# A change to a kernel

A Trainium2 kernel in raw Bass. Each change is traced through the code before it is run; then its result is given, and at the end why.

## The inputs

From the reference program:

~~~python
D_MODEL = 1024
BATCH = 1
SEQ = 128
DEPTH = 1
DEC_BATCH = 1
DEC_SEQ = 256
PAST_LEN = 128
GRID_W = 64
HEAD_DIM = 64
ATTN_HEADS = 8
KV_HEADS = 2
GQA_GROUP = ATTN_HEADS // KV_HEADS
ATTN_WIDTH = ATTN_HEADS * HEAD_DIM
KV_WIDTH = KV_HEADS * HEAD_DIM
ATTN_IN = ATTN_WIDTH + 2 * KV_WIDTH
ATTN_SCALE = HEAD_DIM ** -0.5
Q_BLOCK = 128
ROPE_THETA = 10000.0
ROPE_HALF = HEAD_DIM // 2
ROPE_FREQS = ROPE_HALF // 2
RWKV_HEAD = 64
RWKV_HEADS = 8
RWKV_WIDTH = RWKV_HEADS * RWKV_HEAD
DECAY_RANK = 64
ICLR_RANK = 64
GATE_RANK = 128
RWKV_SIZES = (RWKV_WIDTH, RWKV_WIDTH, RWKV_WIDTH, DECAY_RANK, DECAY_RANK, ICLR_RANK, ICLR_RANK, GATE_RANK)
RWKV_IN = 3 * RWKV_WIDTH + 2 * DECAY_RANK + 2 * ICLR_RANK + GATE_RANK
D_IN = ATTN_IN + RWKV_IN
MIX_WIDTH = ATTN_WIDTH + RWKV_WIDTH
DECAY_SCALE = 0.606531
GN_EPS = 64e-5
N_EXPERTS = 64
TOP_K = 6
N_GROUPS = 8
TOPK_GROUPS = 4
EXPERT_FF = 256
SHARED_FF = 256
ROUTED_SCALE = 2.5
EPS = 1e-6
f32 = jnp.float32
~~~

The reference program's inputs, by name, type and shape:

~~~text
x_prompt: float32 [1, 128, 1024]
x_sample: float32 [1, 256, 1024]
c: float32 [1, 1024]
cache_k: float32 [1, 1, 128, 2, 64]
cache_v: float32 [1, 1, 128, 2, 64]
state_rwkv: float32 [1, 1, 2, 8, 64, 64]
c_ctx: float32 [1024]
w_ada: float32 [1, 1024, 6144]
b_ada: float32 [1, 6144]
g_pre_mix: float32 [1, 1024]
g_post_mix: float32 [1, 1024]
g_pre_ffn: float32 [1, 1024]
g_post_ffn: float32 [1, 1024]
w_in: float32 [1, 1024, 2688]
w_out: float32 [1, 1024, 1024]
q_gain: float32 [1, 64]
k_gain: float32 [1, 64]
mu_prev: float32 [1, 1920]
mu_next: float32 [1, 1920]
decay_w0: float32 [1, 2, 512]
decay_w2: float32 [1, 2, 64, 512]
iclr_a0: float32 [1, 2, 512]
iclr_a2: float32 [1, 2, 64, 512]
gate_g2: float32 [1, 128, 512]
k_k: float32 [1, 512]
k_a: float32 [1, 512]
r_k: float32 [1, 8, 64]
lnx_g: float32 [1, 512]
lnx_b: float32 [1, 512]
router_w: float32 [1, 1024, 64]
router_b: float32 [1, 64]
expert_wg: float32 [1, 64, 1024, 256]
expert_wu: float32 [1, 64, 1024, 256]
expert_wd: float32 [1, 64, 256, 1024]
shared_wg: float32 [1, 1024, 256]
shared_wu: float32 [1, 1024, 256]
shared_wd: float32 [1, 256, 1024]
~~~

## The kernel

This version passes the check below. Parts that the changes do not touch are left out, as marked.

~~~python
from contextlib import ExitStack
import numpy as np
import concourse.bass as bass
from concourse import mybir
F32 = mybir.dt.float32
I32 = mybir.dt.int32
U32 = mybir.dt.uint32
ALU = mybir.AluOpType
ACT = mybir.ActivationFunctionType
AX = mybir.AxisListType
P = 128
D = 1024
KC = D // P
TT = 3
T = TT * P
# ... lines 16 to 23 left out
E_N = 64
TOP_K = 6
# ... lines 26 to 28 left out
N_STATIC, N_SINGLE = 4, 12
N_PAIR = (E_N - N_SINGLE) // 2
N_UNIT = N_SINGLE + N_PAIR
OVER = P * N_UNIT
N_LIST = OVER + T * E_N
NSLOT = 5
def unit_order():
# ... lines 36 to 45 left out
    out, at = [], 0
# ... lines 47 to 50 left out
UNITS = unit_order()
LOADS = [(n, r) for n, (_, ranks, _) in enumerate(UNITS) for r in ranks]
STEPS = [("S", 0), ("S", 1), ("S", 2)] + [("E", m) for m in range(N_UNIT)]
N_STEP = len(STEPS)
STEP_OF = {m: n for n, (kind, m) in enumerate(STEPS) if kind == "E"}
S_LAST = STEPS.index(("S", 2))
PARTS = (slice(0, 640), slice(640, D))
DV, PV = PARTS
# ... lines 59 to 64 left out
def offsets(parts):
    out, at = {}, 0
# ... lines 67 to 70 left out
OFF_C, N_C = offsets(CONSTS)
OFF_E, N_E = offsets(EARLY)
def constant_arrays():
# ... lines 74 to 116 left out
    hs = np.zeros((P, 9, 18))
# ... lines 118 to 136 left out
def turn_read(key):
    kind, i = key
# ... lines 139 to 151 left out
BLOCKS = ((0, 1, 2), (0, 2, 1))
BANK = {("L", 0): 2, ("LT", 0): 4, ("MT", 0): 0, ("RB", 0): 6, ("RK", 0): 2,
# ... lines 154 to 159 left out
def program(nc, A, O):
    ctx = ExitStack()
    with ctx:
# ... lines 163 to 165 left out
        def sem(name):
            if name not in names:
                names[name] = ctx.enter_context(nc.semaphore(name))
            return names[name]
        ps = ctx.enter_context(nc.psum_tensor("ps", [P, 8, 512], F32))
        const = sb("const", N_C)
# ... lines 172 to 174 left out
        adarow = sb("adarow", 2 * 1024)
# ... lines 176 to 183 left out
        def ar(at, n):
            return arena[:, at:at + n]
        def sm(at, n=1):
            return small[:, at:at + n]
        w2d, w2a, g2 = (early[:, N_E + 512 * i:N_E + 512 * i + 512] for i in range(3))
        res = early[:, 0:3 * D].rearrange("p (t n) -> p t n", t=TT)
# ... lines 190 to 199 left out
        LT = [ar(2048 + 1024 * d, 1024).rearrange("p (u t) -> p u t", u=8) for d in range(2)]
        Y = [ar(4096 + 1024 * d, 512).rearrange("p (j h t) -> p j h t", j=4, h=2) for d in range(2)]
        MT = [ar(6144 + 1024 * d, 1024).rearrange("p (u t) -> p u t", u=8) for d in range(2)]
        RB = [ar(8192 + 1024 * d, 1024).rearrange("p (u t) -> p u t", u=8) for d in range(2)]
        RK = [ar(10240 + 1024 * d, 1024).rearrange("p (u t) -> p u t", u=8) for d in range(2)]
# ... lines 205 to 216 left out
        NRING = 6
# ... lines 218 to 233 left out
        woA = [ar(at, D) for at in (20528, 16944, R4 + 7296, R4 + 8320)]
        woR = [ar(at, D) for at in (R4, R4 + D, R4 + 2 * D, R4 + 5760)]
# ... lines 236 to 240 left out
        gbon = adarow[:, 0:1536].rearrange("p (t n) -> p t n", t=TT)
# ... lines 242 to 255 left out
        zero = sm(684).to_broadcast([P, P])
        mod_d = nc.dram_tensor("mod_scratch", [2, 6 * D], F32).ap()
        h2_d = nc.dram_tensor("h2_scratch", [T, D], F32).ap()
        slot_at = [21552, 6144, 0, 12288, 27696]
        slot13 = [ar(s, 4096) for s in slot_at]
        slotd = [ar(s + 4096, 2048) for s in slot_at]
# ... lines 262 to 265 left out
        xg = [adarow[:, 0:D], adarow[:, D:2 * D], ar(37936, D), ar(40368, D)]
        xgT = [ar(18480 + D * i, D).rearrange("p (c t) -> p c t", c=KC) for i in range(2)]
        yb = [ar(20528, D), modrow[:, 0:D]]
        fscr = ar(12288, D)
        ysh = ar(R4, 3072).rearrange("p (t n) -> p t n", t=TT)
# ... lines 271 to 274 left out
        lists = ar(43040, 4 * N_UNIT).bitcast(I32).rearrange("p (u w) -> p u w", w=4)
        slist = ar(41816, 4 * N_STATIC).bitcast(I32).rearrange("p (u w) -> p u w", w=4)
        olist = ar(39600, 768).bitcast(I32).rearrange("p (b e w) -> p b e w", b=3, e=E_N)
        def te(at):
            return ar(at, 192).rearrange("p (t e) -> p t e", t=TT)
        oht = ar(39600, 384).rearrange("p (k e) -> p k e", k=TOP_K)
# ... lines 281 to 286 left out
        p1 = ar(41112, TT * N_STATIC).rearrange("p (t s) -> p t s", t=TT)
        tcnt = ar(41124, N_STATIC)
# ... lines 289 to 294 left out
        flagc = ar(41840, 1)
        flagi = ar(41841, 1)[0:1, :].bitcast(I32)
        ix = ar(41844, 4).bitcast(I32)
        sel = ar(41872, 1152).rearrange("p (t k e) -> p t k e", t=TT, k=TOP_K)
        onehot = [ar(41872 + P * i, P) for i in range(9)] + [ar(39600 + P * i, P) for i in range(3)]
        iota1, iota = sm(300, P), sm(428, E_N)
# ... lines 301 to 308 stand in the diff
            return early[0:parts, 3072 + at:3072 + at + n]
        ranks_c = rk(0, 66)
# ... lines 311 to 316 stand in the diff
        list_d = nc.dram_tensor("slot_lists", [N_LIST, 4], I32).ap()
        def cc(at, n=1):
            return col[:, at:at + n]
        def lanes(ap):
            return ap.unsqueeze(1).unsqueeze(1).to_broadcast([P, 2, 4, ap.shape[1]])
        def unit_list(m):
            return slist[:, m, :] if m < N_STATIC else lists[:, UNITS[m][0], :]
# ... lines 324 to 331 left out
        def _(sp):
            sp.dma_start(sm(16, 16), A["cvec"]).then_inc(sem("d_cvec"), 16)
            def ada(k):
                if k >= KC:
                    sp.wait_ge(sem("ada_in"), k - 2)
                elif k >= NRING:
                    sp.wait_ge(sem("ada_in"), k - NRING + 1)
                sp.dma_start(ring[k], A["w_ada"][k]).then_inc(sem(f"d_big{k % NRING}"), 16)
# ... lines 340 to 347 left out
            sp.dma_start(const[:, :], A["c_main"]).then_inc(sem("d_const"), 16)
# ... lines 349 to 361 left out
            for g in range(2):
                sp.dma_start(adarow[:, g * 1024:(g + 1) * 1024], A["adarows"][g]).then_inc(sem("d_rows"), 16)
# ... lines 364 to 370 left out
            sp.wait_ge(sem("zero"), 3)
# ... lines 372 to 376 left out
            for t in range(TT):
                sp.dma_start(res[:, t, :], A["x"][t * P:(t + 1) * P, :]).then_inc(sem("d_mb"), 16)
            for i, n in enumerate(("lnx_g", "lnx_b")):
                sp.dma_start(lnx[:, i, :], A[n].partition_broadcast(P)).then_inc(sem("d_early"), 16)
# ... lines 381 to 385 left out
            sp.dma_start(rbias, A["router_b"].partition_broadcast(P)).then_inc(sem("d_route"), 16)
# ... lines 387 to 400 left out
            for a, sec in enumerate((2, 4, 3)):
                for s in range(2):
                    sp.dma_start(MB[:, a, s, :], mod_d[s, sec * D:(sec + 1) * D].partition_broadcast(P)
                                 ).then_inc(sem("d_mb"), 16)
            sp.dma_start(slot13[4], A["shared13"]).then_inc(sem("d_shared"), 16)
            sp.dma_start(slotd[4], A["shared_wd"]).then_inc(sem("d_shared"), 16)
            def load_13(j, e):
                k = j % NSLOT
                if j >= NSLOT:
                    sp.wait_ge(sem("gu_ps"), STEP_OF[LOADS[j - NSLOT][0]] + 1)
                sp.dma_start(slot13[k], A["w13"][e]).then_inc(sem(f"d_w13{k}"), 16)
            def load_d(j, e):
                k = j % NSLOT
                if j >= NSLOT:
                    sp.wait_ge(sem("dn_ps"), STEP_OF[LOADS[j - NSLOT][0]] + 1)
                sp.dma_start(slotd[k], A["wd"][e]).then_inc(sem(f"d_wd{k}"), 16)
            def load_expert(j, e):
                load_13(j, e)
                load_d(j, e)
# ... lines 420 to 423 left out
                sp.dma_start(h2_d[t * P:(t + 1) * P, :], h2[:, t, :]).then_inc(sem("d_h2"), 16)
            load_expert(2, 2)
            sp.wait_ge(sem("gu_ps"), S_LAST + 1)
            sp.wait_ge(sem("d_h2"), 48)
            load_expert(3, 3)
            sp.wait_ge(sem("rank"), 6)
# ... lines 430 to 446 stand in the diff
                sp.wait_ge(sem("dn_ps"), N_STEP)
                for b in range(3):
                    with sp.Fori(0, E_N) as e:
                        sp.dma_start(slot13[0], A["w13"][e]).then_inc(sem("d_ov"), 16)
# ... lines 451 to 457 stand in the diff
                for hf in range(2):
                    n = slice(hf * TOP_K * D // 2, (hf + 1) * TOP_K * D // 2)
                    sp.dma_start(yk[t][:, n], src[:, n]).then_inc(sem(f"d_big{2 * t + hf}"), 16)
            for t in range(TT):
                for i, n in enumerate(PARTS):
                    sp.wait_ge(sem("fin"), 2 * t + i + 1)
                    sp.dma_start(O["y"][t * P:(t + 1) * P, n], res[:, t, n]).then_inc(sem("d_out"), 16)
            sp.wait_ge(sem("d_out"), 16 * 12)
        @block.gpsimd
        def _(pool):
            pool.memset(sm(684), 0.0).then_inc(sem("zero"), 1)
            pool.memset(csil.rearrange("p c m -> p (c m)"), 0.0).then_inc(sem("csil"), 1)
            def store_mod(g):
                pool.wait_ge(sem("mod_ev"), g)
                for i in range(4):
                    n = 4 * g + i
                    pool.dma_start(mod_d[:, n * 512:(n + 1) * 512],
# ... lines 475 to 515 left out
            for d in range(2):
                pool.memset(SD[d], 0.0).then_inc(sem("zero"), 1)
            pool.wait_ge(sem("mod_st"), 128)
            pool.dma_start(list_d, A["c_list"]).then_inc(sem("d_list"), 16)
# ... lines 520 to 534 left out
            for b in range(3):
                pool.memset(xg[b], 0.0).then_inc(sem("zero"), 1)
            pool.wait_ge(sem("zero"), 6)
            pool.wait_ge(sem("d_h2"), 48)
            pool.wait_ge(sem("slist"), 2)
            last_token, last_row = T - 1, T * TOP_K - 1
            def gather(n):
                if n >= 4:
                    pool.wait_ge(sem("xt2"), n - 3)
                pool.indirect_dma_start(out=xg[n % 4], out_offset=None, in_=h2_d,
                                        in_offset=bass.IndirectOffsetOnAxis(ap=unit_list(n)[:, 1:2], axis=0),
                                        bounds_check=last_token, oob_is_err=False).then_inc(sem(f"d_xg{n % 4}"), 16)
            def scatter(n):
                pool.wait_ge(sem("yv"), STEP_OF[n] + 1)
                pool.wait_ge(sem("ya"), STEP_OF[n] + 1)
                pool.indirect_dma_start(out=yk_d,
                                        out_offset=bass.IndirectOffsetOnAxis(ap=unit_list(n)[:, 0:1], axis=0),
                                        in_=yb[n % 2], in_offset=None, bounds_check=last_row,
                                        oob_is_err=False).then_inc(sem(f"d_sc{n % 2}"), 16)
            gather(0)
            gather(1)
            gather(2)
            pool.wait_ge(sem("d_list"), 16)
            for t in range(TT):
                pool.wait_ge(sem("route"), 4 + t)
                for k in range(t * TOP_K, (t + 1) * TOP_K):
                    pool.indirect_dma_start(out=list_d,
                                            out_offset=bass.IndirectOffsetOnAxis(ap=desti[:, k:k + 1], axis=0),
                                            in_=rec[:, k, :], in_offset=None, bounds_check=N_LIST - 1,
                                            oob_is_err=False).then_inc(sem("d_list"), 16)
# ... lines 565 to 586 stand in the diff
                        pool.tensor_copy(ix, olist[:, b, bass.ds(e, 1), :].rearrange("p e w -> p (e w)")
                                         ).then_inc(sem("over"), 1)
                        pool.wait_ge(sem("d_h2"), 48)
                        pool.wait_ge(sem("over"), n * 11 + 1)
                        pool.sem_inc(sem("go"), 1)
                        pool.indirect_dma_start(out=xg[0], out_offset=None, in_=h2_d,
                                                in_offset=bass.IndirectOffsetOnAxis(ap=ix[:, 1:2], axis=0),
                                                bounds_check=last_token, oob_is_err=False).then_inc(sem("d_ovx"), 16)
                        pool.wait_ge(sem("d_list"), 16 * (TT * TOP_K + 2))
                        pool.wait_ge(sem("over"), n * 11 + 10)
                        pool.sem_inc(sem("go"), 1)
                        pool.indirect_dma_start(out=yk_d, out_offset=bass.IndirectOffsetOnAxis(ap=ix[:, 0:1], axis=0),
                                                in_=yb[0], in_offset=None, bounds_check=last_row,
                                                oob_is_err=False).then_inc(sem("d_ovx"), 16)
                        pool.wait_ge(sem("d_ovx"), (n + 1) * 32)
                        pool.sem_inc(sem("over"), 1)
            pool.sem_inc(sem("scat"), 1)
        @block.scalar
        def _(act):
            n_own = [0]
            def own(ins):
                n_own[0] += 1
                ins.then_inc(sem("act_own"), 1)
                act.wait_ge(sem("act_own"), n_own[0])
# ... lines 611 to 621 left out
            act.activation(rstd, ss, ACT.Sqrt, scale=1.0 / D, bias=cst("eps")).then_inc(sem("ss"), 1)
            act.wait_ge(sem("moda"), 3)
            for t in range(TT):
                act.wait_ge(sem("xt_ps"), 2 * t + 2)
                for c in range(4, 8):
                    ins = act.activation(hT[:, c, t * P:(t + 1) * P], ps[:, 3 + 2 * t, (c - 4) * P:(c - 3) * P],
                                         ACT.Identity, scale=Acol[:, min(t, 1), c:c + 1],
                                         bias=mcol[:, 0, min(t, 1), c:c + 1])
                ins.then_inc(sem("ht_act"), 1)
            def z(i):
                act.wait_ge(sem("z_ps"), i + 1)
                b = ps[:, TURN_BANK["z", i], 0:T]
                if i < I_W - 1:
                    ins = act.activation(raw[:, i, :], b, ACT.Copy)
                elif i < I_W:
                    ins = act.activation(vown.rearrange("p a t -> p (a t)"), b, ACT.Copy)
# ... lines 638 to 645 left out
                else:
                    j = Z_ORDER[z_place(i)[2]]
                    ins = act.activation(zs[:, j, :], b, ACT.Copy, scale=c1[:, j:j + 1])
                ins.then_inc(sem("z_act"), 1)
            def norm_root(bank, n):
                act.wait_ge(sem("nrm"), n)
                act.activation(rs18, ps[0:18, bank, 0:T], ACT.Sqrt, scale=cst("nscale")[0:18, :],
                               bias=cst("nbias")[0:18, :]).then_inc(sem("nrm"), 1)
            def exponents(n):
# ... lines 655 to 658 left out
                for e, i in enumerate(heads):
                    at = i // 2 * P if n < 2 else 0
                    o = e * nk * P
                    act.activation(Pb[:, o:o + nk * P], ps[:, 1 + i % 2, at:at + nk * P], ACT.Exp,
                                   bias=nmx[:, e:e + 1], accum_out=rsum[:, e:e + 1]).then_inc(sem("ex"), 1)
            def probs_t(n):
# ... lines 665 to 667 left out
                act.activation(PTb[:, 0:512], ps[:, 3, :], ACT.Copy).then_inc(sem("pt_ev"), 1)
                if n >= 2:
                    act.activation(PTb[:, 512:768], ps[:, 4, 0:256], ACT.Copy).then_inc(sem("pt_ev"), 1)
            def decays(dj):
                act.wait_ge(sem("cs"), dj + 1)
                act.activation(Ebuf[:, dj], Ibuf[:, dj], ACT.Exp, scale=-DECAY_SCALE)
                act.activation(Ibuf[:, dj], Ibuf[:, dj], ACT.Exp, scale=DECAY_SCALE).then_inc(sem("ei"), 1)
# ... lines 675 to 691 left out
            act.activation(kown, ps[:, 2, 0:P], ACT.Copy).then_inc(sem("kown"), 1)
            act.activation(kall[:, P:2 * P], ps[:, 2, P:2 * P], ACT.Copy).then_inc(sem("kown"), 1)
# ... lines 694 to 697 left out
            for kv in range(2):
                act.wait_ge(sem("dup_ps"), kv + 1)
                act.activation(kdup[:, kv, :], ps[:, 3 + kv, :], ACT.Copy).then_inc(sem("kown"), 1)
# ... lines 701 to 725 left out
            for j in range(4):
                act.activation(sqB[:, j, :], zs[:, 4 + j, :], ACT.Square, scale=cc(C_KK + j)).then_inc(sem("sq"), 1)
# ... lines 728 to 761 left out
            for p in range(3):
                for d in range(2):
                    for par in range(2):
                        act.wait_ge(sem("lt_ps"), 4 * p + 2 * d + par + 1)
                        act.activation(LT[d][:, 4 * par:4 * par + 4, :].rearrange("p u t -> p (u t)"),
                                       ps[:, BANK["LT", d] + par, :], ACT.Copy).then_inc(sem("lt_ev"), 1)
                    for par in range(2):
                        act.wait_ge(sem("rk_ps"), 4 * p + 2 * d + par + 1)
                        act.activation(RK[d][:, 4 * par:4 * par + 4, :].rearrange("p u t -> p (u t)"),
                                       ps[:, BANK["RK", d] + par, :], ACT.Copy).then_inc(sem("rk_ev"), 1)
                for l in range(len(LEVELS) + 1):
# ... lines 773 to 781 left out
                    if p < 2 and l < 4:
# ... lines 783 to 786 left out
                        act.activation(bktok[d][:, 4 * h:4 * h + 4, :].rearrange("p a t -> p (a t)"),
                                       ps[:, 2 + l % 2, :], ACT.Copy).then_inc(sem("bk_ev"), 1)
# ... lines 789 to 794 left out
                for k in range(2):
                    for d in range(2):
                        h = d if k == 0 else 1 - d
                        act.wait_ge(sem("w_ps"), 4 * p + 2 * k + d + 1)
                        act.activation(Ws[d][:, :, h, :], ps[:, 6 + d, :].rearrange("p (j h v) -> p j h v", j=4, h=2)[:, :, h, :],
                                       ACT.Copy, scale=-1.0).then_inc(sem("w_ev"), 1)
# ... lines 801 to 807 left out
            for t in range(TT):
                act.wait_ge(sem("rw_ps"), t + 1)
                act.activation(rwT[:, :, t * P:(t + 1) * P], ps[:, 6 + t % 2, :].rearrange("p (a t) -> p a t", a=4),
                               ACT.Copy).then_inc(sem("rw_ev"), 1)
            def y_first(t):
# ... lines 813 to 819 left out
                act.activation(ry[:, t:t + 1], ssy[:, t:t + 1], ACT.Sqrt, scale=1.0 / D, bias=cst("eps")
                               ).then_inc(sem("yrt"), 1)
            def y_second(t):
                act.wait_ge(sem("x1"), t + 1)
                if t:
                    act.wait_ge(sem("xsq"), t)
                act.activation(h2[:, t, :], res[:, t, :], ACT.Square, accum_out=ssx[:, t:t + 1]).then_inc(sem("xsq"), 1)
                act.wait_ge(sem("xsq"), t + 1)
                act.activation(rx[:, t:t + 1], ssx[:, t:t + 1], ACT.Sqrt, scale=1.0 / D, bias=cst("eps")
                               ).then_inc(sem("xrt"), 1)
            def h2_t(t):
                for hf in range(2):
                    act.wait_ge(sem("ht2_ps"), 2 * t + hf + 1)
                    act.activation(h2T[:, 4 * hf:4 * hf + 4, t * P:(t + 1) * P],
                                   ps[:, 6 + hf, :].rearrange("p (c t) -> p c t", c=4), ACT.Copy
# ... lines 835 to 852 left out
            def tokens_t(m):
                act.wait_ge(sem("xt2"), m + 1)
                if m >= 2:
                    act.wait_ge(sem("gu_ps"), STEP_OF[m - 2] + 1)
                act.activation(xgT[m % 2][:, 4:8, :].rearrange("p c t -> p (c t)"), ps[:, 1, :], ACT.Copy
                               ).then_inc(sem("xta"), 1)
            def out_half(n):
                kind, m = STEPS[n]
                act.wait_ge(sem("dn_ps"), n + 1)
                if kind == "S":
                    act.activation(ysh[:, m, 512:1024], ps[:, 6, :], ACT.Copy).then_inc(sem("ya"), 1)
                    return
                if m >= 2:
                    act.wait_ge(sem(f"d_sc{m % 2}"), 16 * (m // 2))
                act.activation(yb[m % 2][:, 512:1024], ps[:, 6, :], ACT.Copy,
                               scale=unit_list(m)[:, 2:3].bitcast(F32)).then_inc(sem("ya"), 1)
            def hidden_t(n):
                act.wait_ge(sem("at2"), n + 1)
                if n >= 2:
                    act.wait_ge(sem("dn_ps"), n - 1)
                act.activation(hidT[n % 2].rearrange("p c t -> p (c t)"), ps[:, 4, 0:2 * P], ACT.Copy
# ... lines 874 to 878 left out
            out_half(0)
            for n in range(2, N_STEP):
                kind, m = STEPS[n]
                if n == N_STEP - 1:
                    out_half(n - 1)
                silu(n)
                if n + 1 < N_STEP:
                    tokens_t(STEPS[n + 1][1])
                if n < N_STEP - 1:
# ... lines 888 to 893 stand in the diff
                for b in range(3):
                    with act.Fori(0, E_N) as e:
                        n = e + b * E_N
                        act.wait_ge(sem("over"), n * 11 + 2)
                        act.activation(xgT[0].rearrange("p c t -> p (c t)"),
                                       ps[:, 0:2, :].rearrange("p a n -> p (a n)"), ACT.Copy).then_inc(sem("over"), 1)
                        act.wait_ge(sem("over"), n * 11 + 4)
                        act.activation(sgl[0], ps[:, 2, 0:FF], ACT.Silu).then_inc(sem("over"), 1)
                        act.wait_ge(sem("over"), n * 11 + 7)
                        act.activation(hidT[0].rearrange("p c t -> p (c t)"), ps[:, 4, 0:2 * P], ACT.Copy
                                       ).then_inc(sem("over"), 1)
                        act.wait_ge(sem("over"), n * 11 + 9)
# ... lines 906 to 912 stand in the diff
                act.wait_ge(sem("xsq"), TT + 2 * t + 1)
                own(act.activation(bst[:, t:t + 1], sst[:, t:t + 1], ACT.Identity, scale=1.0 / D, bias=cst("eps")))
                act.wait_ge(sem("moe"), t + 1)
                act.activation(fscr[:, DV], ysh[:, t, DV], ACT.Square, accum_out=ssx[:, t:t + 1]
                               ).then_inc(sem("xsq"), 1)
                act.wait_ge(sem("xsq"), TT + 2 * t + 2)
                act.activation(rx[:, t:t + 1], ssx[:, t:t + 1], ACT.Sqrt, scale=1.0 / D, bias=bst[:, t:t + 1]
                               ).then_inc(sem("xrt"), 1)
        @block.vector
        def _(dve):
            n_own = [0]
            def own(ins):
                n_own[0] += 1
                ins.then_inc(sem("dve_own"), 1)
                dve.wait_ge(sem("dve_own"), n_own[0])
            told = {}
            def tell(ins, name):
                told[name] = told.get(name, 0) + 1
                ins.then_inc(sem(name), 1)
                dve.wait_ge(sem(name), told[name])
            def mod(g):
# ... lines 934 to 936 left out
                b = adarow[:, (g - 1) * 1024:(g - 1) * 1024 + 512]
                m = adarow[:, (g - 1) * 1024 + 512:g * 1024]
# ... lines 939 to 943 left out
                tell(dve.tensor_tensor(out, out, m, ALU.mult), "mod_ev")
            dve.wait_ge(sem("ss"), 4)
            own(dve.reciprocal(rstd, rstd))
            for t in range(TT):
                tell(dve.tensor_scalar(xin[:, t, :], xin[:, t, :], rstd[:, t:t + 1], None, ALU.mult), "xn")
# ... lines 949 to 953 left out
            tell(dve.tensor_tensor(mod_a, ps[:, 0, :], ada_a, ALU.add), "moda")
# ... lines 955 to 970 left out
            def shift(i):
# ... lines 972 to 975 left out
                for m, off in ((C_MP, -1), (C_MN, 1)):
                    for lo, hi in ((0, P), (P, T)):
# ... lines 978 to 981 left out
                        if (m, lo) == (C_MN, P):
                            tell(ins, "z_dve")
# ... lines 984 to 1070 left out
            dve.wait_ge(sem("zero"), 1)
# ... lines 1072 to 1254 left out
            dve.wait_ge(sem("d_mb"), 144)
# ... lines 1256 to 1277 left out
            def tokens_t(m):
                dve.wait_ge(sem("xt2"), m + 1)
                if m >= 2:
                    dve.wait_ge(sem("gu_ps"), STEP_OF[m - 2] + 1)
                dve.tensor_copy(xgT[m % 2][:, 0:4, :].rearrange("p c t -> p (c t)"), ps[:, 0, :]
                                ).then_inc(sem("xtv"), 1)
            def out_half(n):
                kind, m = STEPS[n]
                dve.wait_ge(sem("dn_ps"), n + 1)
                if kind == "S":
                    dve.tensor_copy(ysh[:, m, 0:512], ps[:, 5, :]).then_inc(sem("yv"), 1)
                    return
                if m >= 2:
                    dve.wait_ge(sem(f"d_sc{m % 2}"), 16 * (m // 2))
                dve.tensor_scalar(yb[m % 2][:, 0:512], ps[:, 5, :], unit_list(m)[:, 2:3].bitcast(F32), None,
                                  ALU.mult).then_inc(sem("yv"), 1)
# ... lines 1294 to 1319 left out
            own(dve.memset(em[:, :, TOP_K:8], -1e30))
# ... lines 1321 to 1335 left out
            dve.tensor_copy(vals[:, :, :, 2], gate[:, :, 0:N_STATIC])
            own(dve.tensor_tensor(vals[:, :, :, 0], q[:, :, 0:N_STATIC], wide(tok6, N_STATIC), ALU.add))
# ... lines 1338 to 1340 left out
            own(dve.scalar_tensor_tensor(out=p1, in0=pos[:, :, 0:N_STATIC], scalar=1.0, in1=emask[:, :, 0:N_STATIC],
                                         op0=ALU.add, op1=ALU.mult))
            for s in range(N_STATIC):
                for t in range(TT):
                    ins = dve.tensor_scalar(onehot[TT * s + t], iota1, p1[:, t, s:s + 1], None, ALU.is_equal)
# ... lines 1346 to 1348 left out
            made = ps[:, 1, 0:4 * N_STATIC].rearrange("p (s w) -> p s w", w=4)
            own(dve.tensor_scalar(tcnt, made[:, :, 3], -float(BIG), float(BIG), ALU.mult, ALU.add))
# ... lines 1351 to 1360 left out
            own(dve.tensor_scalar(base, ps[:, 0, 320:384], N_SINGLE + N_PAIR - 0.5, float(64 * N_UNIT - N_PAIR),
# ... lines 1362 to 1364 left out
            dve.tensor_scalar(place, iota[0:E_N, :], rcol, None, ALU.is_equal).then_inc(sem("rank"), 1)
            own(dve.tensor_scalar(cap, cap, 128.0, None, ALU.add))
            own(dve.tensor_tensor(pdif, pos, rep(cap, TT), ALU.subtract))
            own(dve.scalar_tensor_tensor(out=pmain, in0=pos, scalar=float(N_UNIT), in1=rep(base, TT),
                                         op0=ALU.mult, op1=ALU.add))
            own(dve.scalar_tensor_tensor(out=pover, in0=pdif, scalar=float(E_N), in1=rep(iota, TT),
                                         op0=ALU.mult, op1=ALU.add))
            own(dve.tensor_scalar(pdif, pdif, -0.5, None, ALU.is_gt))
            own(dve.scalar_tensor_tensor(out=pover, in0=pover, scalar=float(OVER), in1=pmain,
# ... lines 1374 to 1376 left out
            def by_choice(t, v):
                own(dve.tensor_tensor(oht, sel[:, t], rep(v[:, t, :], TOP_K), ALU.mult))
            gk = rec[:, :, 2].bitcast(F32).rearrange("p (t k) -> p t k", t=TT)
            def choices(t):
                own(dve.tensor_tensor(sel[:, t], rep(q[:, t, :], TOP_K), wide(kplace[:, t, :], E_N), ALU.is_equal))
# ... lines 1382 to 1385 left out
                dve.tensor_copy(desti[:, t * TOP_K:(t + 1) * TOP_K], dest[:, t, :]).then_inc(sem("route"), 1)
# ... lines 1387 to 1389 left out
            out_half(0)
# ... lines 1391 to 1393 left out
            for n in range(2, N_STEP):
                kind, m = STEPS[n]
                if n == N_STEP - 1:
                    out_half(n - 1)
                hidden(n)
                if n + 1 < N_STEP:
# ... lines 1400 to 1410 stand in the diff
                for b in range(3):
                    with dve.Fori(0, E_N) as e:
                        n = e + b * E_N
                        dve.wait_ge(sem("over"), n * 11 + 5)
                        dve.tensor_tensor(hid[0], sgl[0], ps[:, 2, FF:2 * FF], ALU.mult).then_inc(sem("over"), 1)
# ... lines 1416 to 1438 stand in the diff
            ident = cst("ident")
            def mm(out, lhsT, rhs, start=True, stop=True):
                return pe.matmul(out, lhsT, rhs, start=start, stop=stop, skip_group_check=True)
            def tr(out, in_, n=P):
                return pe.transpose(out, in_, ident[0:n, 0:n])
            def ada(k):
# ... lines 1445 to 1447 left out
                pe.wait_ge(sem(f"d_big{k % NRING}"), 16 * (k // NRING + 1))
# ... lines 1449 to 1462 left out
            def z(i):
                b = turn(("z", i))
                if I_LORA <= i < I_K:
# ... lines 1466 to 1469 left out
                    r = slice(64 * d, 64 * d + 64)
# ... lines 1471 to 1493 left out
            halves = (slice(0, 64), slice(64, P))
# ... lines 1495 to 1518 left out
            def scores(n):
# ... lines 1520 to 1523 left out
                for i in heads:
                    h, at = 4 * kv + i, i // 2 * P if n < 2 else 0
# ... lines 1526 to 1528 left out
            def probs_t(n):
# ... lines 1530 to 1533 left out
                for kt in range(nk):
                    for e in range(len(heads)):
                        at = kt * 256 + e * P
# ... lines 1537 to 1663 left out
            values_t(2)
            z(36)
            pe.wait_ge(sem("pm"), 9)
            pe.wait_ge(sem("prep"), 4)
            pe.wait_ge(sem("vt_ev"), 2 * TT)
            def products(p, d, kind):
# ... lines 1670 to 1687 stand in the diff
                if p:
                    pe.wait_ge(sem("o_ev"), 2 * p)
                else:
                    pe.wait_ge(sem("pm"), 10)
                    pe.wait_ge(sem("prep"), 5)
                products(p, 0, "MT")
# ... lines 1694 to 1699 left out
                products(p, 1, "L")
# ... lines 1701 to 1709 left out
                for l in range(len(LEVELS) + 1):
                    for d in range(2):
# ... lines 1712 to 1716 left out
                        if l == len(LEVELS):
                            continue
# ... lines 1719 to 1724 left out
                        for j in range(4):
                            for h, par in ((0, 0), (1, 1), (0, 1), (1, 0)):
                                xs = X[d][halves[h], 2 * j + par, :].rearrange("p (n a s) -> p n a s", a=2, s=s)[:, :, d, :]
                                ins = mm(ps[halves[par], BANK["HZ", d] + h, 32 * j:32 * j + 32],
                                         LT[d][halves[h], 4 * par + j, halves[h]], xs)
                        ins.then_inc(sem("h_ps"), 1)
                    if l == len(LEVELS):
                        continue
# ... lines 1733 to 1738 left out
                    for d in range(2):
                        pe.wait_ge(sem("h_ev"), 10 * p + 2 * l + d + 1)
                        pe.wait_ge(sem("t_ev"), 12 * p + 2 * l + d + 1)
                        for j in range(4):
                            for par, h in ((0, 0), (1, 1), (0, 1), (1, 0)):
                                ins = mm(ps[halves[h], BANK["HZ", d] + par, 32 * j:32 * j + 32],
                                         Y[d][halves[par], j, h, :], Hs[d][halves[par], h, j, :])
                        ins.then_inc(sem("zz_ps"), 1)
                    if p < 2 and l < 4:
# ... lines 1748 to 1754 left out
                        m, at = (bM, kM)[h], BLOCKS[d][p] * P
                        for j in range(4):
                            ins = tr(ps[:, 2 + l % 2, j * P:(j + 1) * P], m[:, 4 * d + j, at:at + P])
# ... lines 1758 to 1774 left out
                    pe.wait_ge(sem("sp"), 2)
                if p == 2:
                    pe.wait_ge(sem("s_ev"), 4)
                for d in range(2):
                    blk = BLOCKS[d][p]
                    first = [True, True]
                    for j in range(4):
                        for h in range(2):
                            ts = slice(blk * P + 64 * h, blk * P + 64 * h + 64)
# ... lines 1784 to 1815 left out
                for d in range(2):
                    blk = BLOCKS[d][p]
                    ts = slice(blk * P, (blk + 1) * P)
# ... lines 1819 to 1947 left out
            def up_step(n):
                kind, m = STEPS[n]
# ... lines 1950 to 1954 left out
                _, ranks, at = UNITS[m]
                pe.wait_ge(sem("xtv"), m + 1)
                pe.wait_ge(sem("xta"), m + 1)
                for j in at:
                    pe.wait_ge(sem(f"d_w13{j % NSLOT}"), 16 * (j // NSLOT + 1))
                if len(ranks) == 1:
                    up(2 + n % 2, xgT[m % 2], s13(at[0] % NSLOT), "gu_ps")
                    return
                for c in range(KC):
                    for i in range(2):
                        r = slice(64 * i, 64 * i + 64)
                        ins = mm(ps[r, 2 + n % 2, :], xgT[m % 2][:, c, r], s13(at[i] % NSLOT)[:, c, :],
# ... lines 1967 to 1973 left out
            def down_step(n):
                kind, m = STEPS[n]
                pe.wait_ge(sem("hta"), n + 1)
                if n:
                    pe.wait_ge(sem("yv"), n)
                    pe.wait_ge(sem("ya"), n)
                if kind == "S":
                    down(5, hidT[n % 2], sd(4), "dn_ps")
                    return
                _, ranks, at = UNITS[m]
                for j in at:
                    pe.wait_ge(sem(f"d_wd{j % NSLOT}"), 16 * (j // NSLOT + 1))
                if len(ranks) == 1:
                    down(5, hidT[n % 2], sd(at[0] % NSLOT), "dn_ps")
                    return
                for hf in range(2):
                    for c in range(2):
                        for i in range(2):
                            r = slice(64 * i, 64 * i + 64)
                            ins = mm(ps[r, 5 + hf, :], hidT[n % 2][:, c, r],
                                     sd(at[i] % NSLOT)[:, c, hf * 512:(hf + 1) * 512], c == 0, c == 1)
                ins.then_inc(sem("dn_ps"), 1)
# ... lines 1996 to 2004 left out
            for n in range(2, N_STEP):
                kind, m = STEPS[n]
                if n == N_STEP - 1:
                    down_step(n - 1)
                up_step(n)
                if n + 1 < N_STEP:
                    tokens_t(STEPS[n + 1][1])
                if n < N_STEP - 1:
# ... lines 2013 to 2017 left out
            down_step(N_STEP - 1)
            pe.wait_ge(sem("route"), 9)
            flag = pe.value_load(flagi[0:1, 0:1], min_val=0, max_val=1)
            with pe.If(flag > 0):
                pe.wait_ge(sem("yv"), N_STEP)
                pe.wait_ge(sem("ya"), N_STEP)
                for b in range(3):
                    with pe.Fori(0, E_N) as e:
# ... lines 2026 to 2028 left out
                            ins = tr(ps[:, c // 4, (c % 4) * P:(c % 4 + 1) * P], xg[0][:, c:D:KC])
                        ins.then_inc(sem("over"), 1)
                        pe.wait_ge(sem("over"), n * 11 + 3)
                        pe.wait_ge(sem("d_ov"), (n + 1) * 32)
                        up(2, xgT[0], s13(0), "over")
                        pe.wait_ge(sem("over"), n * 11 + 6)
# ... lines 2035 to 2047 stand in the diff
    def tiles(v, n):
        return v.reshape(n, P).T
    a = {"c_main": main, "c_early": early}
    a["x"] = np.concatenate([f["x_prompt"][0], f["x_sample"][0]], 0)
    a["cvec"] = np.stack([f["c_ctx"], f["c"][0]], 0).reshape(2, P, KC).transpose(1, 2, 0).reshape(P, 2 * KC)
# ... lines 2053 to 2058 left out
    zero = np.zeros(D, np.float32)
    gains = np.stack([zero, zero, f["g_post_mix"][0], zero, f["g_pre_ffn"][0], f["g_post_ffn"][0]])
    one = np.ones(D, np.float32)
    gains = np.stack([zero, zero, f["g_post_mix"][0], one, f["g_pre_ffn"][0], f["g_post_ffn"][0]])
# ... lines 2063 to 2086 left out
    rec = np.zeros((P, TT, TOP_K, 4), np.int32)
    token = np.arange(T, dtype=np.int32).reshape(TT, P).T
    rec[..., 0] = token[:, :, None] * TOP_K + np.arange(TOP_K, dtype=np.int32)
# ... lines 2090 to 2092 left out
    choice = np.arange(TOP_K, dtype=np.float32)
    a["c_route"] = np.concatenate([
        np.tile(row + 1, (P, 1)), np.tile(row[:E_N], (P, 1)), rec.reshape(P, -1).view(np.float32),
        np.tile((TOP_K * tile[:, None] + choice + 1).reshape(1, -1), (P, 1)),
        (TOP_K * (P * tile[None, :] + row[:, None]) - TOP_K * tile - 1)], 1).astype(np.float32)
    vals = np.zeros((P, TT, N_STATIC, 4), np.float32)
# ... lines 2099 to 2103 left out
    key = np.where(e < N_STATIC, 1e6 - 1e5 * e, 63 - e).astype(np.float32)
# ... lines 2105 to 2110 left out
def kernel(**inputs):
# ... lines 2112 to 2114 left out
    arrays, ins, outs = {}, {}, {}
    for name, a in host_layout(inputs).items():
        arrays[f"in_{name}"] = a
        ins[name] = nc.dram_tensor(f"in_{name}", a.shape, mybir.dt.from_np(a.dtype), kind="ExternalInput").ap()
    for name, shape in OUTS:
        outs[name] = nc.dram_tensor(f"out_{name}", shape, F32, kind="ExternalOutput").ap()
# ... lines 2121 to 2126 left out
~~~

## The check

Each version is built for the chip and then run in the instruction-level simulator with its race detector on. The run must end, and the outputs must be finite and agree with the reference within bounds. A version can fail by a data race, a semaphore race, a deadlock, NaN or inf, wrong values, a read of memory that it has not written, or a refusal by the build. The simulator fills memory that was never written with NaN and refuses most reads of bytes that still belong to an earlier tile.

## Change 1, to the kernel above

~~~diff
--- before.py
+++ after.py
@@ -301,8 +301,10 @@
         rec = sm(492, 72).bitcast(I32).rearrange("p (k w) -> p k w", w=4)
         kplace, tok6 = sm(564, 18).rearrange("p (t k) -> p t k", t=TT), sm(582, TT)
         rbias = sm(585, E_N)
-        Gf = ar(27696, 2 * D).rearrange("p (s n) -> p s n", s=2)
-        yk = [ar(s, TOP_K * D) for s in (21552, 0, 6144)]
+        Gf = [ar(41872, D), const[:, P:P + D]]
+        yk = [ar(slot_at[i], TOP_K * D) for i in (4, 0, 1)]
+        ygf = [adarow[:, 0:D], adarow[:, D:2 * D], ar(37936, D)]
+        zrow, tokf, tok3 = ar(41872, D), ar(41396, 1), ar(41400, TT)
         ssx, rx = sm(269, 3), sm(272, 3)
         sst, bst = sm(275, 3), sm(278, 3)
         def rk(at, n, parts=P):
@@ -311,6 +313,7 @@
         keyr, keyc, ahead = rk(66, E_N, E_N), rk(130, 1, E_N), rk(132, E_N, E_N)
         base, cap, rcol, place = rk(196, E_N), rk(260, E_N), rk(324, 1, E_N), rk(326, E_N, E_N)
         expert_at = rk(390, E_N, 1).bitcast(I32)
+        last_at = rk(456, TT * P)
         pmain, pdif = (a.rearrange("p (t e) -> p t e", t=TT) for a in (rk(456, 192), rk(648, 192)))
         vals = rk(840, 48).rearrange("p (t s w) -> p t s w", t=TT, s=N_STATIC)
         yk_d = nc.dram_tensor("expert_rows", [T * TOP_K, D], F32).ap()
@@ -430,17 +433,19 @@
             def expert(j):
                 r = LOADS[j][1]
                 return sp.value_load(expert_at[0:1, r:r + 1], min_val=0, max_val=E_N - 1)
-            for j in range(N_STATIC, E_N):
+            for j in range(N_STATIC, E_N - 1):
                 load_13(j, expert(j))
                 if j == N_STATIC + 2:
                     sp.wait_ge(sem("dn_ps"), S_LAST + 1)
                 if j - 2 >= N_STATIC:
                     load_d(j - 2, expert(j - 2))
+            load_d(E_N - 3, expert(E_N - 3))
+            load_13(E_N - 1, expert(E_N - 1))
             for j in range(E_N - 2, E_N):
                 load_d(j, expert(j))
-            sp.wait_ge(sem("dn_ps"), STEP_OF[LOADS[E_N - NSLOT][0]] + 1)
+            sp.wait_ge(sem("d_list"), 16 * (TT * TOP_K + 3))
             for s in range(2):
-                sp.dma_start(Gf[:, s, :], mod_d[s, 5 * D:6 * D].partition_broadcast(P)).then_inc(sem("d_mb"), 16)
+                sp.dma_start(Gf[s], mod_d[s, 5 * D:6 * D].partition_broadcast(P)).then_inc(sem("d_mb"), 16)
             sp.wait_ge(sem("route"), 9)
             flag = sp.value_load(flagi[0:1, 0:1], min_val=0, max_val=1)
             with sp.If(flag > 0):
@@ -451,7 +456,7 @@
                         sp.dma_start(slotd[0], A["wd"][e]).then_inc(sem("d_ov"), 16)
                         sp.wait_ge(sem("over"), (e + b * E_N + 1) * 11)
                         sp.sem_inc(sem("go"), 1)
-            sp.wait_ge(sem("dn_ps"), N_STEP)
+            sp.wait_ge(sem("dn_ps"), N_STEP - 1)
             sp.wait_ge(sem("scat"), 1)
             for t in range(TT):
                 src = yk_d[t * P * TOP_K:(t + 1) * P * TOP_K, :].rearrange("(p k) n -> p (k n)", k=TOP_K)
@@ -565,22 +570,30 @@
             pool.memset(xg[3], 0.0).then_inc(sem("zero"), 1)
             pool.wait_ge(sem("zero"), 7)
             gather(3)
+            pool.memset(zrow, 0.0).then_inc(sem("zero"), 1)
             scatter(0)
             pool.wait_ge(sem("d_list"), 16 * (TT * TOP_K + 1))
             pool.dma_start(lists, list_d[0:OVER].rearrange("(p u) w -> p u w", p=P)).then_inc(sem("d_list"), 16)
             pool.wait_ge(sem("d_list"), 16 * (TT * TOP_K + 2))
-            for n in range(1, N_UNIT):
+            gather(4)
+            pool.wait_ge(sem("zero"), 8)
+            pool.indirect_dma_start(out=yk_d,
+                                    out_offset=bass.IndirectOffsetOnAxis(ap=unit_list(N_UNIT - 1)[:, 0:1], axis=0),
+                                    in_=zrow, in_offset=None, bounds_check=last_row,
+                                    oob_is_err=False).then_inc(sem("d_list"), 16)
+            scatter(1)
+            for n in range(2, N_UNIT - 1):
                 if n + 3 < N_UNIT:
                     gather(n + 3)
                 scatter(n)
             pool.wait_ge(sem("route"), 9)
             flag = pool.value_load(flagi[0:1, 0:1], min_val=0, max_val=1)
             for i in range(2):
-                pool.wait_ge(sem(f"d_sc{i}"), 16 * (N_UNIT // 2))
+                pool.wait_ge(sem(f"d_sc{i}"), 16 * ((N_UNIT - i) // 2))
             with pool.If(flag > 0):
                 pool.dma_start(olist, list_d[OVER:N_LIST].rearrange("(b p e) w -> p b e w", b=3, p=P)
                                ).then_inc(sem("d_list"), 16)
-                pool.wait_ge(sem("d_list"), 16 * (TT * TOP_K + 3))
+                pool.wait_ge(sem("d_list"), 16 * (TT * TOP_K + 4))
                 for b in range(3):
                     with pool.Fori(0, E_N) as e:
                         n = e + b * E_N
@@ -888,6 +901,8 @@
                     out_half(n - 1)
                 hidden_t(n)
             out_half(N_STEP - 1)
+            act.activation(yb[1][:, 0:512], ps[:, 5, :], ACT.Copy,
+                           scale=unit_list(N_UNIT - 1)[:, 2:3].bitcast(F32)).then_inc(sem("yv"), 1)
             act.wait_ge(sem("route"), 9)
             flag = act.value_load(flagi[0:1, 0:1], min_val=0, max_val=1)
             with act.If(flag > 0):
@@ -906,7 +921,7 @@
                         act.activation(yb[0], ps[:, 5:7, :].rearrange("p a n -> p (a n)"), ACT.Copy,
                                        scale=ix[:, 2:3].bitcast(F32)).then_inc(sem("over"), 1)
             for t in range(TT):
-                act.wait_ge(sem("rows_ps"), t + 1)
+                act.wait_ge(sem("rows_ps"), TT + t)
                 act.wait_ge(sem("xsq"), TT + 2 * t)
                 act.activation(fscr[:, PV], ps[:, t, 0:D - 640], ACT.Square, accum_out=sst[:, t:t + 1]
                                ).then_inc(sem("xsq"), 1)
@@ -1400,11 +1415,16 @@
                     tokens_t(STEPS[n + 1][1])
                 if n < N_STEP - 1:
                     out_half(n - 1)
+                if n == STEP_OF[6]:
+                    own(dve.tensor_copy(tokf, unit_list(N_UNIT - 1)[:, 1:2]))
+                    for t in range(TT):
+                        own(dve.tensor_scalar(tok3[:, t:t + 1], tokf, float(1 - P * t), None, ALU.add))
+                        own(dve.tensor_scalar(last_at[:, t * P:(t + 1) * P], iota1, tok3[:, t:t + 1], None,
+                                              ALU.is_equal))
                 if n == S_LAST + 1:
                     dve.wait_ge(sem("route"), 8)
                     own(dve.tensor_reduce(flagc[0:1, :], ps[0:1, 7, 192:320], AX.X, ALU.max))
                     dve.tensor_scalar(flagi, flagc[0:1, :], float(OVER), None, ALU.is_ge).then_inc(sem("route"), 1)
-            out_half(N_STEP - 1)
             dve.wait_ge(sem("route"), 9)
             flag = dve.value_load(flagi[0:1, 0:1], min_val=0, max_val=1)
             with dve.If(flag > 0):
@@ -1416,23 +1436,31 @@
             def total(t, ks):
                 for k in ks:
                     dve.wait_ge(sem(f"d_big{2 * t + 2 * k // TOP_K}"), 16 * (3 * KC // NRING + 1))
-                    ins = dve.tensor_tensor(ysh[:, t, DV], ysh[:, t, DV], yk[t][:, k * D:k * D + 640], ALU.add)
-                    own(ins) if k < TOP_K - 1 else tell(ins, "moe")
+                    own(dve.tensor_tensor(ysh[:, t, DV], ysh[:, t, DV], yk[t][:, k * D:k * D + 640], ALU.add))
+            def add_last(t):
+                dve.wait_ge(sem("rows_ps"), TT)
+                own(dve.tensor_tensor(ysh[:, t, 0:512], ysh[:, t, 0:512], ps[:, 3 + t, :], ALU.add))
+                tell(dve.tensor_tensor(ysh[:, t, 512:640], ysh[:, t, 512:640], ps[:, 6, t * P:(t + 1) * P], ALU.add),
+                     "moe")
+                own(dve.tensor_tensor(ygf[t][:, DV], ysh[:, t, DV], Gf[min(t, 1)][:, DV], ALU.mult))
             def final(t):
-                s = min(t, 1)
+                dve.wait_ge(sem("xsq"), TT + 2 * t + 1)
+                own(dve.tensor_tensor(ygf[t][:, PV], ps[:, t, 0:D - 640], Gf[min(t, 1)][:, PV], ALU.mult))
                 dve.wait_ge(sem("xrt"), TT + t + 1)
                 own(dve.reciprocal(rx[:, t:t + 1], rx[:, t:t + 1]))
-                for n, y in ((DV, ysh[:, t, DV]), (PV, ps[:, t, 0:D - 640])):
-                    own(dve.scalar_tensor_tensor(out=ysh[:, t, n], in0=y, scalar=rx[:, t:t + 1],
-                                                 in1=Gf[:, s, n], op0=ALU.mult, op1=ALU.mult))
-                    tell(dve.tensor_tensor(res[:, t, n], res[:, t, n], ysh[:, t, n], ALU.add), "fin")
+                for n in PARTS:
+                    tell(dve.scalar_tensor_tensor(out=res[:, t, n], in0=ygf[t][:, n], scalar=rx[:, t:t + 1],
+                                                  in1=res[:, t, n], op0=ALU.mult, op1=ALU.add), "fin")
             total(0, range(TOP_K))
-            total(1, range(3))
+            total(1, range(TOP_K))
             dve.wait_ge(sem("d_mb"), 144 + 32)
+            add_last(0)
+            total(2, range(3))
             final(0)
-            total(1, range(3, TOP_K))
-            total(2, range(TOP_K))
+            add_last(1)
+            total(2, range(3, TOP_K))
             final(1)
+            add_last(2)
             final(2)
         @block.tensor
         def _(pe):
@@ -1670,18 +1698,22 @@
                 lh, rh, name = {"L": (aM, bM, "l_ps"), "LT": (bM, aM, "lt_ps"), "MT": (kM, aM, "m_ps"),
                                 "RB": (bM, rM, "m_ps"), "RK": (kM, rM, "rk_ps")}[kind]
                 at = BLOCKS[d][p] * P
-                for par in range(2):
-                    r, b = halves[par], BANK[kind, d] + par
-                    for j in range(4):
-                        if kind == "L":
-                            for h in range(2):
-                                ts = slice(at + 64 * h, at + 64 * h + 64)
-                                ins = mm(ps[halves[h], b, j * 64:(j + 1) * 64], lh[r, 4 * d + j, ts], rh[r, 4 * d + j, ts])
-                        else:
-                            ts = slice(at, at + P)
-                            ins = mm(ps[:, b, j * P:(j + 1) * P], lh[r, 4 * d + j, ts], rh[r, 4 * d + j, ts])
-                    if kind != "L" or par:
-                        ins.then_inc(sem(name), 1)
+                ts = slice(at, at + P)
+                for j in range(4):
+                    if kind == "L":
+                        for h, par in ((0, 0), (1, 1), (0, 1), (1, 0)):
+                            r, hs = halves[par], slice(at + 64 * h, at + 64 * h + 64)
+                            ins = mm(ps[halves[h], BANK[kind, d] + par, j * 64:(j + 1) * 64],
+                                     lh[r, 4 * d + j, hs], rh[r, 4 * d + j, hs])
+                        continue
+                    for par in range(2):
+                        r = halves[par]
+                        ins = mm(ps[:, BANK[kind, d] + par, j * P:(j + 1) * P], lh[r, 4 * d + j, ts],
+                                 rh[r, 4 * d + j, ts])
+                        if j == 3:
+                            ins.then_inc(sem(name), 1)
+                if kind == "L":
+                    ins.then_inc(sem(name), 1)
             for p in range(3):
                 products(p, 0, "L")
                 products(p, 0, "LT")
@@ -2035,13 +2067,24 @@
                         hid_t(4, hid[0], "over")
                         pe.wait_ge(sem("over"), n * 11 + 8)
                         down(5, hidT[0], sd(0), "over")
+            def rows(t):
+                mm(ps[:, t, 0:D - 640], ident, ysh[:, t, PV], t == 0, False)
+                for k in range(TOP_K):
+                    pe.wait_ge(sem(f"d_big{2 * t + 2 * k // TOP_K}"), 16 * (3 * KC // NRING + 1))
+                    ins = mm(ps[:, t, 0:D - 640], ident, yk[t][:, k * D + 640:(k + 1) * D], False, False)
+                return ins
+            def last_unit(t):
+                at = last_at[:, t * P:(t + 1) * P]
+                mm(ps[:, 3 + t, :], at, yb[1][:, 0:512])
+                mm(ps[:, 6, t * P:(t + 1) * P], at, yb[1][:, 512:640])
+                return mm(ps[:, t, 0:D - 640], at, yb[1][:, PV], t > 0, True)
+            rows(0)
+            pe.wait_ge(sem("yv"), N_STEP)
             pe.wait_ge(sem("ya"), N_STEP)
             for t in range(TT):
-                mm(ps[:, t, 0:D - 640], ident, ysh[:, t, PV], True, False)
-                for k in range(TOP_K):
-                    pe.wait_ge(sem(f"d_big{2 * t + 2 * k // TOP_K}"), 16 * (3 * KC // NRING + 1))
-                    ins = mm(ps[:, t, 0:D - 640], ident, yk[t][:, k * D + 640:(k + 1) * D], False, k == TOP_K - 1)
-                ins.then_inc(sem("rows_ps"), 1)
+                last_unit(t).then_inc(sem("rows_ps"), 1)
+            for t in range(1, TT):
+                rows(t).then_inc(sem("rows_ps"), 1)
 def host_layout(inputs):
     f = {k: np.ascontiguousarray(np.asarray(v)) for k, v in inputs.items()}
     main, early = constant_arrays()
~~~

### Trace

1. Hunks in order.
 - Names: `Gf` moves to `ar(41872, D)` and `const[:, P:P + D]`. `yk` becomes slots 4, 0, 1. New: `ygf`, `zrow`, `tokf`, `tok3`, `last_at`.
 - SP: tail loads reordered; `Gf` loads wait on `d_list`; `dn_ps` wait drops to `N_STEP - 1`.
 - Pool: `zrow` memset, zero scatter for unit 37, no `scatter(37)`, new `d_sc` and `d_list` counts.
 - ACT: copies bank 5 into `yb[1]`, increments `yv`; `rows_ps` waits become `TT + t`.
 - DVE: builds `last_at`, drops its last `out_half`, adds `add_last`, rewrites `final`.
 - PE: `products` order; tail split into `rows` and `last_unit` (banks 0 to 6).

2. Constants: N_PAIR = 26, N_UNIT = 38, N_STEP = 41, STEP_OF[m] = m+3. Unit 37 is step 40, even, so its gate/up bank is 2.

3. Pool order. Gathers 0 to 3 and `scatter(0)` come first, then `gather(4)`, zero scatter, `scatter(1)`. The loop runs n = 2 (`gather(5)`) to n = 34 (`gather(37)`), ending with `scatter(36)`. Even scatters 0..36 number 19 = 38//2; odd scatters 1..35 number 18 = 37//2. Both `d_sc` waits match. ACT's `out_half(40)` wants `d_sc1` at 16*(37//2) = 16*18, which is the scatter of unit 35, so `yb[1]` is free.

4. `d_list`: table 1, eighteen record scatters, `lists` 1, zero scatter 1, total 21 = TT*TOP_K+3; `olist` makes 22. Could SP's wait for 21 be met by a mixture? Not even with the flag set: before `pool.If` Pool waits for the full counts of `d_sc0` and `d_sc1`, and their last scatters follow the zero scatter on the same queue and post on all 16 engines, so `olist` is issued behind it. SWDGE completions from two DMAs in flight can mix, but these two are not in flight together; the wait guards `zrow` against `Gf[0]`. With 384*6 assignments over 64 experts the mean is 36 against 64 or 128 places, so the overflow branch is probably not taken. The route data are not printed.

5. `zrow` overlaps `sel` and `onehot` (41872 to 43024 against 42896). Does a DVE read remain? Pool passed `route` 6 before, and `desti` for t = 2 follows the `sel` uses through `own`; `slist` 2 covers the static lists. The memset raises `zero` to 8 (1+2+3+1+1), and Pool waits for 8 before the DMA reads it. `lists` begins at 43040, clear of it.

6. Are unit 37's rows right? The zero scatter writes its `yk_d` rows; its values come through `last_at`. Token index p in tile t gives tok+1-128t, compared with `iota1` = 1..128. Lane = slot, column = token, so `lhsT = last_at` sums the slots of each token. Empty slots carry an index that the bounded gather rejects (at least 384), giving at least 129 for t = 2: no match.

7. Has `lists` arrived when DVE reads it at n = 9? `out_half(8)` just before waits `dn_ps` 9, which needs unit 5's gather, issued after Pool's `d_list` 20 wait. `last_at` covers rk 456 to 840, the dead `pmain`/`pdif`; `expert_at` ends at 454 and `vals` starts at 840. Every chained DVE write is under `own`, which is the semaphore the Trainium skill's VectorE page demands for same-engine read-after-write. PE reads it after `yv` 41, well behind.

8. `yv` now has two incrementers. Could ACT's count stand in for DVE's fortieth? ACT needs `dn_ps` 41, and `down_step(40)` first waits `yv` 40 and `ya` 40. So DVE's forty precede it, and Pool's largest wait is 40. `pe.wait_ge(sem("yv"), N_STEP)` then covers both halves of `yb[1]` and the reads of banks 5 and 6.

9. SP tail. The reordered sequence is d(60), 13(62) around the loop end, then d(61), 13(63), d(62), d(63). `load_d(61)` waits on load 56's unit, at or before 34; its down does not need load 63, so no cycle. Per-slot order is kept.

10. `yk` slots: unit 37 holds loads 62, 63 (slots 2, 3) or only 63. At `dn_ps` 40 units through 36 have finished, freeing slots 4, 0, 1. `scat` still follows the last scatter, and SP's `d_list` 21 covers the zero scatter. ACT's `fscr` at 12288 is slot 3, touched only after `rows_ps` 3, when PE is past unit 37.

11. PE tail. `rows(0)` opens bank 0 with start and does not stop; `last_unit(0)` adds with start False. For t = 1, `last_unit` starts bank 1, then `rows(1)` accumulates with start False; the stop flag in between has no effect by the PSUM page. Bank 6 gets three groups with start: each clears bits only, and none accumulates, so columns 0:128, 128:256, 256:384 all survive. Banks 3, 4, 5 take 512 columns each. Does `rows(0)` wait on something behind it? Its `d_big` loads need `scat` and `dn_ps` 40, neither after it.

12. `rows_ps`: three from `last_unit`, then 4 and 5. ACT waits 3, 4, 5: bank 0 complete at 3, bank 1 at 4, bank 2 at 5. DVE reads bank t in `final` after `xsq` TT+2t+1, so ACT's square of that bank has finished. DVE's banks 3..6 were finished at 3 and PE then writes only 1 and 2. No collision. Each DVE operation takes one PSUM input, as required.

13. `ygf` reuses xg[0..2]; PE's transposes are behind `rows_ps` 3. `moe` still counts one per tile, `fin` two, and ACT's and DVE's overlap on `ysh[:, t, DV]` is reads only. `d_mb` 176 precedes the first `Gf` use. The algebra (y·G)·rx + res equals the former.

14. `const[:, P:P + D]` is overwritten while `ident` and `cst("eps")` are still needed. The layout in `CONSTS` is left out; ident at 0:128 fits the slice's start, and eps must lie past 1152. Earlier constant readers are behind SP's `load_d(63)` wait (about `dn_ps` 39). `tokf` at 41396 clears `xg[3]` (ends 41392); hidden neighbours are not printed.

15. `products`: bank BANK+par is always fed from row half par, so no two row tiles share a bank. "L" increments once on the last matmul, and matmuls complete in order; other kinds increment per par at j = 3. Counts are unchanged, and the removed order carried no waits.

16. No certain fault appears. The riskiest new accesses are the shared `yv` count, closed by `pe.wait_ge(sem("yv"), n)` in `down_step`, and the `const` reuse, whose layout is unseen. The forecast is that the version should pass.

Verdict before the run: it passes the check (chance of passing: 80 in 100).

### Result

The version passed the check. It also gave the right result on a Trainium2 chip.

## Why change 1 passed

A near version failed with a semaphore race:

~~~text
SemaphoreRace: DVE (I-5594) waits for semaphore $225 rows_ps >= 3, which can be met by PE (I-10540) (incremented it to 1), PE (I-10543) (incremented it to 2), PE (I-10546) (incremented it to 3) and also by PE (I-10540) (incremented it to 1), PE (I-10543) (incremented it to 2), PE (I-10546) (incremented it to 3), PE (I-10547) (incremented it to 4), PE (I-10560) (incremented it to 5): on hardware the wait may pass after either.
~~~

From that version to this one:

~~~diff
--- before.py
+++ after.py
@@ -922,5 +922,5 @@
                                        scale=ix[:, 2:3].bitcast(F32)).then_inc(sem("over"), 1)
             for t in range(TT):
-                act.wait_ge(sem("rows_ps"), TT + t + 1)
+                act.wait_ge(sem("rows_ps"), TT + t)
                 act.wait_ge(sem("xsq"), TT + 2 * t)
                 act.activation(fscr[:, PV], ps[:, t, 0:D - 640], ACT.Square, accum_out=sst[:, t:t + 1]
@@ -2069,5 +2069,5 @@
                         down(5, hidT[0], sd(0), "over")
             def rows(t):
-                mm(ps[:, t, 0:D - 640], ident, ysh[:, t, PV], True, False)
+                mm(ps[:, t, 0:D - 640], ident, ysh[:, t, PV], t == 0, False)
                 for k in range(TOP_K):
                     pe.wait_ge(sem(f"d_big{2 * t + 2 * k // TOP_K}"), 16 * (3 * KC // NRING + 1))
@@ -2084,5 +2084,4 @@
             for t in range(TT):
                 last_unit(t).then_inc(sem("rows_ps"), 1)
-            pe.sem_inc(sem("rows_ps"), 1)
             for t in range(1, TT):
                 rows(t).then_inc(sem("rows_ps"), 1)
~~~

The fragile place is `rows_ps`. `last_unit(0)` to `last_unit(2)` raise it to 3, and `rows(1)` and `rows(2)` raise it to 5. DVE's `dve.wait_ge(sem("rows_ps"), TT)` must mean that all three last units have landed before it reads banks 3 to 6.

It holds because every increment is a `.then_inc(sem("rows_ps"), 1)` on a matmul. The Trainium skill's PSUM page states that matmuls complete in program order and that engine-attached updates fire on completion.

The near version had `pe.sem_inc(sem("rows_ps"), 1)` between the two loops. The same page says that a sequencer-only instruction waits for earlier work to be dispatched, not completed, so that count could arrive early and lift the semaphore to 3 with a last unit unfinished. The message fits: I-10540, I-10543 and I-10546 are three matmuls apart, as in `last_unit`. I-10547 is likely the bare increment. I-10560 follows it by 13, the six waits and seven matmuls of `rows(1)`.

Removing the increment drops the total by one, so ACT's wait becomes `TT + t`: 3, 4 and 5, when banks 0, 1 and 2 are complete in turn. The hunk in `rows` mends a second fault, which the message does not report: with start True, `rows(1)` and `rows(2)` would overwrite what `last_unit` had put in banks 1 and 2. The near version was not run on a chip.

The trace in hindsight. The forecast was right. Step 12 decided the matter the message concerns: its counts 3, 4 and 5 recount correctly. It did not say why they are ordered, namely that each rides on a matmul; step 15 used that fact only for `products`, and step 16 ranked `yv` and the `const` reuse as riskiest instead.

One detail is false: step 9 puts d(60) before 13(62), but the loop's last iteration calls `load_13(j, expert(j))` for 62 before it calls `load_d` for 60. Its finding that there is no cycle is unaffected.

Step 14 rested on the left-out `CONSTS` layout and step 6 on unprinted list defaults; the pass and the right chip result support both for this input. Step 4's question, a `d_list` mixture of the zero scatter and `olist`, is closed under `pool.If(flag > 0)` too, since Pool first waits for the full counts of `d_sc0` and `d_sc1`, whose last scatters follow the zero scatter on the same queue. Nothing printed shows that branch being taken, so the pass does not test the branch itself.

To carry over. When a wait counts several matmul completions on one semaphore and stops short of its total, check that every increment is attached to a matmul, or is ordered after the increments before it, or after the wait or the increments that the wait counts; a bare `pe.sem_inc` on that semaphore without such an order can arrive before earlier matmuls finish. When such an increment is added or removed, recount every later wait.
